# A change to a kernel

A Trainium2 kernel in raw Bass. Each change is traced through the code before it is run; then its result is given, and at the end why.

## The inputs

From the reference program:

~~~python
D_MODEL = 1024
BATCH = 1
SEQ = 1024
DEPTH = 1
N_BRANCH = 4
BW = 256
EPS = 1e-6
RWKV_HEADS = 4
RWKV_HEAD = BW // RWKV_HEADS
RWKV_DECAY_LORA = 64
RWKV_A_LORA = 64
RWKV_SHIFT_WIDTH = 3 * BW + RWKV_DECAY_LORA + RWKV_A_LORA
RWKV_LN_EPS = 64e-5
HGRN_HEADS = 4
HGRN_EXPAND = BW // HGRN_HEADS
HGRN_VHEAD = BW // HGRN_HEADS
HGRN_CHUNK = 64
RET_HEADS = 4
RET_VHEAD = BW // RET_HEADS
RET_QKHEAD = RET_VHEAD // 2
RET_QK = RET_HEADS * RET_QKHEAD
RET_CHUNK = 128
ROPE_BASE = 10000.0
LRU_BLOCKS = 4
LRU_BLOCK = BW // LRU_BLOCKS
CONV_WIDTH = 4
LRU_C = 8.0
IN_SPLITS = (
    BW, BW, BW, RWKV_DECAY_LORA, RWKV_A_LORA, BW,
    BW, BW, BW, BW,
    RET_QK, RET_QK, BW, BW,
    BW, BW,
    N_BRANCH * D_MODEL,
)
IN_WIDTH = sum(IN_SPLITS)
kernel_name = "hybrid_rwkv7_hgrn2_retnet_rglru_trunk"
~~~

The reference program's inputs, by name, type and shape:

~~~text
x: float32 [1, 1024, 1024]
c: float32 [1, 1024]
norm_g: float32 [1, 1024]
w_mod: float32 [1, 1024, 3072]
b_mod: float32 [1, 3072]
w_in: float32 [1, 1024, 7552]
rwkv_mu: float32 [1, 896]
rwkv_w0: float32 [1, 256]
rwkv_w2: float32 [1, 64, 256]
rwkv_a0: float32 [1, 256]
rwkv_a2: float32 [1, 64, 256]
rwkv_kk: float32 [1, 256]
rwkv_ka: float32 [1, 256]
rwkv_rk: float32 [1, 256]
rwkv_ln_g: float32 [1, 256]
rwkv_ln_b: float32 [1, 256]
hgrn_lb: float32 [1, 256]
hgrn_norm_g: float32 [1, 256]
ret_norm_g: float32 [1, 256]
lru_conv_w: float32 [1, 4, 256]
lru_conv_b: float32 [1, 256]
lru_wa: float32 [1, 4, 64, 64]
lru_ba: float32 [1, 256]
lru_wx: float32 [1, 4, 64, 64]
lru_bx: float32 [1, 256]
lru_lam: float32 [1, 256]
w_branch: float32 [1, 4, 256, 1024]
w_out: float32 [1, 1024, 1024]
final_g: float32 [1024]
~~~

## The kernel

This version passes the check below. Parts that the changes do not touch are left out, as marked.

~~~python
from contextlib import ExitStack
import numpy as np
import concourse.bass as bass
from concourse import mybir
F32 = mybir.dt.float32
F32R = mybir.dt.float32r
ACT = mybir.ActivationFunctionType
ALU = mybir.AluOpType
P = 128
T = 1024
D = 1024
BW = 256
KT = D // P
HALF = 512
NT = T // P
# ... lines 16 to 26 left out
PARAMS = (("c", 8), ("norm_g", 8), ("b_mod", 16), ("mu", 7), ("w0", 2), ("a0", 2), ("kk", 2), ("ka", 2),
          ("rk", 2), ("ln_g", 2), ("ln_b", 2), ("lb", 2), ("hgrn_g", 2), ("ret_g", 2), ("conv_w", 8),
          ("conv_b", 2), ("ba", 2), ("bx", 2), ("lam", 2), ("eps", 1), ("ln_eps", 1), ("gamma_c", 1))
# ... lines 30 to 61 left out
def build(nc, ins, out_d):
    x_d, w_mod_d, w_in_d, w_branch_d, w_out_d = (ins[n] for n in ("x", "w_mod", "w_in", "w_branch", "w_out"))
    with ExitStack() as ctx:
# ... lines 65 to 69 left out
        def after(s):
            counts[s.name] = counts.get(s.name, 0) + 1
            return counts[s.name]
# ... lines 73 to 78 left out
        s_hn_a_ready = sem("hn_a_ready")
# ... lines 80 to 93 left out
        s_hn_hi_ready = sem("hn_hi_ready")
# ... lines 95 to 104 left out
        s_hn_f32_ready = sem("hn_f32_ready")
        s_xn_ready = sem("xn_ready")
        s_xn_turned = sem("xn_turned")
        s_cond_wide = sem("cond_wide")
        s_gains_ready = sem("gains_ready")
# ... lines 110 to 171 left out
        s_squares_step = sem("squares_step")
# ... lines 173 to 202 left out
        s_h_ready = sem("h_ready")
        s_h_rms = sem("h_rms")
        s_out_ready = sem("out_ready")
        s_stored = [sem(f"stored{i}") for i in range(4)]
        s_vector_step = sem("vector_step")
        hn_hi_at = -(-nc.sbuf_base // 32) * 32
        hn_hi = sb("hn_hi", [P, KT, T], F32R)
# ... lines 210 to 226 left out
        small = sb("small", [P, 80])
        bank = [ctx.enter_context(nc.psum_tensor(f"bank{i}", [P, HALF], F32)) for i in range(8)]
# ... lines 229 to 231 left out
            return slots[:, i:i + 2, :]
        def pc(name, j=0):
            a = PCOL[name][0] + j
            return par[:, a:a + 1]
        def pcs(name):
            a, b = PCOL[name]
            return par[:, a:b]
        def mod_bank(quarter):
            return bank[(2, 3, 6, 7)[quarter]][:, :]
        def tb(name):
            a, b = TCOL[name]
            return tab[:, a:b]
        def st(a, n):
            return stage[:, a:a + n]
        ident, blockones = tb("ident"), tb("blockones")
        cond, ssq, rs, gs, sh = (small[:, a:a + 8] for a in (0, 8, 16, 24, 32))
# ... lines 248 to 253 stand in the diff
        mod_prod = w_raw[1][:, :, :]
        cond_wide = slot(1).rearrange("p (k c) -> p k c", c=P)
        mod4 = small[:, 76:80]
        w_mod = [slot(2 + i) for i in range(8)]
        hn_f32 = [st(HALF * i, HALF) for i in range(4)]
        scratch = st(2048, T)
        reset = st(3200, T)
        kz_tm = st(0, T).rearrange("p (i c) -> p i c", c=P)
        rope_tmp = [st(1024, HALF), st(1536, HALF)]
        ret_p = [st(2048 + 512 * i, 512).rearrange("p (h t) -> p h t", h=4) for i in range(2)]
        ret_r = st(4224, 256)
        ret_q = [st(4480, 512).rearrange("p (h t) -> p h t", h=4), st(3072, 512).rearrange("p (h t) -> p h t", h=4)]
        ret_kv = st(3584, 256)
        spent = tab[:, TCOL["perm"][0]:TCOL["decay"][1]]
        Ep = [a.rearrange("p (g t) -> p g t", t=65) for a in (st(0, 260), spent[:, 0:260])]
        a_r = st(260, 512).rearrange("p (a g t) -> p g a t", a=2, t=C)
# ... lines 270 to 321 left out
        merged_hi = [hn_hi[:, i, :] for i in range(2)]
        merged_lo = [hn_lo[:, i, :] for i in range(2)]
        xr = [over(f"xr{i}", hn_hi_at + row * (2 + i)) for i in range(4)]
        final_g = over("final_gain", hn_hi_at + row * 6)
        fin_tmp = over("fin_tmp", hn_hi_at + row * 7)
        fin_squares = over("fin_squares", hn_lo_at + row * 2)
        block = ctx.enter_context(nc.Block())
        @block.sync
        def _(sp):
            sp.dma_start(par[:, :], ins["params"]).then_inc(s_params_landed, 16)
            for i in range(NT // 2):
                sp.dma_start(slot(MERGED + i), x_d[0, i * P:(i + 1) * P, :]).then_inc(s_x_landed[i], 16)
            for half in range(2):
                for k in range(KT):
# ... lines 336 to 340 left out
                    src = w_mod_d[0, k * P:(k + 1) * P, 0:2 * D].rearrange("p (g c) -> p g c", g=2)
# ... lines 342 to 345 left out
            for i in range(NT // 2, NT):
# ... lines 347 to 380 left out
        def _(pool):
# ... lines 382 to 391 left out
            def split_y(b, j, cols, y_hi_count):
                pool.wait_ge(s_y_hi_ready, y_hi_count)
                lo = y_lo[Y_SLOT[b]][:, j, cols]
                nc.gpsimd.tensor_tensor(lo, slot(Y_SLOT[b] + j)[:, cols], y_hi[:, Y_HI[b] + j, cols].bitcast(F32),
                                        ALU.subtract).then_inc(s_y_lo_ready, 1)
            merge = 0
            for p in range(2):
                pool.wait_ge(s_w_landed[p], 16)
                if p:
                    pool.wait_ge(s_mod_pieces, len(MOD_PE[0]) + MOD_PE[1].index(4) + 1)
                    pool.wait_ge(s_mod_acc, len(MOD_DVE[0]) + MOD_DVE[1].index(5) + 1)
                for q in range(FIRST):
                    cols = slice(q * P, (q + 1) * P)
                    nc.gpsimd.tensor_copy(w4_hi[p][:, :, cols], w4_raw[p][:, :, cols]).then_inc(s_pool_step, 1)
                    pool.wait_ge(s_pool_step, after(s_pool_step))
                    nc.gpsimd.tensor_tensor(w4_lo[p][:, :, cols], w4_raw[p][:, :, cols],
                                            w4_hi[p][:, :, cols].bitcast(F32), ALU.subtract).then_inc(s_w4_ready, 1)
# ... lines 409 to 415 stand in the diff
                    pool.wait_ge(s_w_landed[p], 16 * (bi - FIRST + 2))
                    if bi > FIRST:
                        if p == 0:
                            pool.wait_ge(s_w_first_used, bi - FIRST)
                        else:
                            pool.wait_ge(s_proj_done, 2 * bi)
                    nc.gpsimd.tensor_copy(w_hi[p][:, :, :], w_raw[p][:, :, :]).then_inc(s_pool_step, 1)
                    pool.wait_ge(s_pool_step, after(s_pool_step))
                    nc.gpsimd.tensor_tensor(w_lo[p][:, :, :], w_raw[p][:, :, :],
                                            w_hi[p][:, :, :].bitcast(F32), ALU.subtract).then_inc(s_w_lo_ready, 1)
                if BULK[bi] >= MG:
                    b, m = MERGE_TILES[merge]
                    h, z = merge % 2, merge // 2
                    pool.wait_ge(s_w_branch_landed[h], 16 * (z + 1))
                    nc.gpsimd.tensor_copy(w_branch_hi[h][:, :, :], w_branch[h][:, :, :]).then_inc(s_pool_step, 1)
                    pool.wait_ge(s_pool_step, after(s_pool_step))
# ... lines 432 to 443 left out
                if BULK_AT[MG + 8 * 3 + 6] <= bi < BULK_AT[MG + 8 * 3 + 6] + 2:
# ... lines 445 to 448 left out
                    nc.gpsimd.tensor_scalar(slot(18 + j), slot(18 + j), pc("ret_g", j), None, ALU.mult)\
# ... lines 450 to 458 left out
        def _(pe):
# ... lines 460 to 484 left out
            def stream(bi, ct, banks, parts=(0, 1, 2, 3), ks=(0, 1, 2, 3)):
                for p in range(2):
                    for n in range(2):
# ... lines 488 to 492 left out
                        for k4 in ks:
                            k = 4 * p + k4
                            for q, (h, w) in enumerate(((hn_hi, w_hi), (hn_lo, w_hi), (hn_hi, w_lo))):
# ... lines 496 to 527 left out
                pe.wait_ge(s_y_lo_ready, Y_LO_COUNT[b][n])
                if mi == AHEAD:
                    pe.wait_ge(s_roots, 16)
                elif mi:
                    pe.wait_ge(s_merged, 2 * mi - 1 + n)
                o = bank[(4 if mi == AHEAD else 2) + n][:, :]
                hi, lo = y_hi[:, Y_HI[b]:Y_HI[b] + 2, n * HALF:(n + 1) * HALF], y_lo[y][:, :, n * HALF:(n + 1) * HALF]
                w_h, w_l = w_branch_hi[mi % 2], w_branch_lo[mi % 2]
                for k in range(2):
                    for q, (w, h) in enumerate(((w_h, hi), (w_h, lo), (w_l, hi))):
                        last = mm(o, w[:, k, :], h[:, k, :], start=(k == 0 and q == 0),
                                  stop=(k == 1 and q == 2))
                last.then_inc(s_br_done, 1)
                if n == 1:
                    state["merge"] += 1
                    state["after_merge"] = True
# ... lines 544 to 552 stand in the diff
                for i4 in range(4):
                    last = pe.transpose(bank[4 + u % 4][:, i4 * P:(i4 + 1) * P],
                                        slot(MERGED + 4 * n + i4)[:, k * P:(k + 1) * P], ident)
                last.then_inc(s_xn_turned, 1)
            def modulation_rows(half):
                for k in MOD_PE[half]:
                    pe.wait_ge(s_w_mod_landed[k], 16 * (half + 1))
                    for e in range(2):
                        last = mm(mod_bank(2 * half + e).rearrange("p (g c) -> p g c", g=2), cond_wide[:, k, :],
                                  w_mod[k].rearrange("p (g c) -> p g c", g=2)[:, :, 2 * e * P:2 * (e + 1) * P],
                                  start=(k == MOD_PE[half][0]), stop=False)
                    last.then_inc(s_mod_pieces, 1)
            def modulation(half):
                pe.wait_ge(s_mod_acc, len(MOD_DVE[0]) + half * len(MOD_DVE[1]))
                for e in range(2):
                    mm(mod_bank(2 * half + e).rearrange("p (g c) -> p g c", g=2), ones_wide,
# ... lines 569 to 577 left out
            def first_products(n, k, q):
                p, k4 = k // 4, k % 4
                cols = slice(q * P, (q + 1) * P)
                for z, (h, w) in enumerate(((hn_hi, w4_hi), (hn_lo, w4_hi), (hn_hi, w4_lo))):
                    last = mm(bank[q][:, :], w[p][:, k4, cols], h[:, k, n * HALF:(n + 1) * HALF],
# ... lines 583 to 588 left out
            pe.wait_ge(s_ident_landed, 16)
            warm(20)
            pe.wait_ge(s_cond_wide, 1)
            modulation_rows(0)
            modulation(0)
            pe.wait_ge(s_xn_ready, 4)
            for u in range(4):
                turn_x(u)
            warm(12)
            for k in range(2):
                hn_tile(k)
                for q in range(2):
                    if k == 0:
                        pe.wait_ge(s_w4_ready, q + 1)
                    first_products(0, k, q)
            pe.wait_ge(s_mod_read, 1)
# ... lines 605 to 611 stand in the diff
            modulation(1)
            for k in range(2, 4):
                hn_tile(k)
                for q in range(3):
                    first_products(0, k, q)
            for u in range(6, 8):
                pe.wait_ge(s_mod_read, u - 3)
                turn_x(u)
            pe.wait_ge(s_w4_ready, 4)
            for k in range(4):
                first_products(0, k, 3)
            for k in range(4, 8):
                hn_tile(k)
                for q in range(2):
                    if k == 4:
                        pe.wait_ge(s_w4_ready, 4 + q + 1)
# ... lines 628 to 636 left out
            for k in range(8):
                hn_tile(8 + k)
                for q in range(2):
                    if k == 0:
                        pe.wait_ge(s_evac, q + 1)
                    first_products(1, k, q)
                if k < 4:
                    turn_x(12 + k)
            for q in range(2, 4):
                pe.wait_ge(s_evac, q + 1)
                for k in range(8):
                    first_products(1, k, q)
            pe.wait_ge(s_tables_landed, TAB_DMAS)
            pe.wait_ge(s_lru_w_landed, 128)
            for j in range(2):
                pe.wait_ge(s_conv_ready, j + 1)
# ... lines 653 to 659 stand in the diff
                        mm(bank[q][:, :], lru_w[:, 2 * g + j, :], slot(4 + j)[:, n * HALF:(n + 1) * HALF],
                           start=True, stop=True).then_inc(s_gates_done, 1)
            project(8)
            project_part(0)
            pe.wait_ge(s_a_tanh, 1)
            for j in range(2):
                for g in range(2):
                    for n in range(2):
                        if j == 0:
                            pe.wait_ge(s_gates_ready, 4 + 2 * g + n + 1)
                        else:
                            pe.wait_ge(s_gates_ready, 8 + 2 * g + n + 1)
                        r = slice(64 * g, 64 * g + 64)
                        mm(bank[4 + 2 * g + n][:, :], wa2[r, j * P:(j + 1) * P],
                           slot(16)[r, n * HALF:(n + 1) * HALF], start=True, stop=True).then_inc(s_gates_done, 1)
                project_part(1 + j)
# ... lines 676 to 704 left out
            v_c = pair(22).rearrange("p a t -> p (a t)").rearrange("p (i c) -> p i c", i=NT)
# ... lines 706 to 713 left out
            for i in range(NT):
                ts = slice(i * P, (i + 1) * P)
                if i + 1 < NT:
# ... lines 717 to 814 left out
            def rwkv_chunk(i, c):
# ... lines 816 to 852 left out
                fill(1 if c == 0 else 4 if i + 1 < NT else 1)
            for i in range(NT):
# ... lines 855 to 884 left out
            v_b = pair(8).rearrange("p a t -> p (a t)").rearrange("p (i c) -> p i c", i=NT)
# ... lines 886 to 888 left out
            for i in range(NT):
# ... lines 890 to 898 left out
                halves = [slice(64 * hh, 64 * hh + 64) for hh in range(2)]
                for j in range(2):
                    for hh, r in enumerate(halves):
                        c0 = 320 + j * 64
                        mm(bank[6 + hh][0:64, c0:c0 + 64], zd[r, 0, j, 0:64], zd[r, 0, j, 64:128], start=True, stop=True)
                for j in range(2):
                    for nb in (0, 2):
                        for hh, r in enumerate(halves):
# ... lines 907 to 910 left out
                for j in range(2):
                    if j == 1:
                        fill(1)
                    for l in range(NLOW):
                        for nb in range(4):
                            for hh, r in enumerate(halves):
# ... lines 917 to 944 left out
                fill(5 if i + 1 < NT else 2)
# ... lines 946 to 964 left out
            def out_products(tt, n, ks):
                for k in ks:
                    for q, (m, w) in enumerate(((merged_hi, out_w_hi), (merged_lo, out_w_hi), (merged_hi, out_w_lo))):
                        last = mm(bank[(2 * tt + n) % 8][:, :], m[tt % 2][:, k * P:(k + 1) * P],
# ... lines 969 to 980 left out
            for tt in range(1, NT):
                for n in range(2):
                    if tt >= 4:
                        pe.wait_ge(s_out_read, 2 * (tt - 4) + n + 1)
                    if n == 0:
                        pe.wait_ge(s_merged_lo_ready, tt + 2)
                    out_products(tt, n, (2, 3, 4, 5, 6, 7, 0, 1)).then_inc(s_out_done, 1)
        @block.scalar
        def _(act):
            act.dma_start(ident, ins["tables"][:, 0:P]).then_inc(s_ident_landed, 16)
            def halves(n):
                return slice(n * HALF, (n + 1) * HALF)
# ... lines 993 to 995 left out
            def squares_of_x(n):
                for i in range(4 * n, 4 * n + 4):
                    act.wait_ge(s_x_landed[i], 16)
                    nc.scalar.activation(scratch, slot(MERGED + i), ACT.Square, accum_out=ssq[:, i:i + 1])\
                        .then_inc(s_squares_step, 1)
                    act.wait_ge(s_squares_step, after(s_squares_step))
                half = slice(4 * n, 4 * n + 4)
                nc.scalar.activation(rs[:, half], ssq[:, half], ACT.Sqrt, scale=1.0 / D, bias=pc("eps"))\
                    .then_inc(s_x_rms, 1)
                after(s_x_rms)
            def normalise_x(n):
                act.wait_ge(s_rs_ready, n + 1)
                for i in range(4 * n, 4 * n + 4):
                    nc.scalar.activation(slot(MERGED + i), slot(MERGED + i), ACT.Copy, scale=rs[:, i:i + 1])\
                        .then_inc(s_xn_ready, 1)
                    after(s_xn_ready)
            squares_of_x(0)
            normalise_x(0)
            def scaled(o, u):
                act.wait_ge(s_xn_turned, u + 1)
                if u < 8:
                    act.wait_ge(s_gains_ready, u // 2 + 1)
                return nc.scalar.activation(o, bank[4 + u % 4][:, :], ACT.Identity, scale=gs[:, u % 8:u % 8 + 1],
                                            bias=sh[:, u % 8:u % 8 + 1])
            def first_evac(q):
                n, ct = q // FIRST, BULK[q % FIRST]
                act.wait_ge(s_proj_done, q + 1)
# ... lines 1023 to 1029 stand in the diff
                after(s_hn_hi_ready)
            squares_of_x(1)
            for u in range(4, 8):
                scaled(hn_hi[:, u, halves(0)], u).then_inc(s_hn_hi_ready, 1)
                after(s_hn_hi_ready)
            normalise_x(1)
            act.wait_ge(s_mod_done, 4)
            first_evac(0)
            first_evac(1)
            for u in range(8, 16):
                scaled(hn_hi[:, u % 8, halves(1)], u).then_inc(s_hn_hi_ready, 1)
                after(s_hn_hi_ready)
                if u in (9, 11):
                    first_evac(2 + (u - 9) // 2)
            act.wait_ge(s_params_ready, 1)
            nc.scalar.activation(sc2, sc1, ACT.Exp, scale=-1.0).then_inc(s_params_exp, 1)
            after(s_params_exp)
# ... lines 1047 to 1050 left out
            def evac(count):
                for _ in range(count):
# ... lines 1053 to 1055 left out
                    for n in range(2):
                        act.wait_ge(s_proj_done, 2 * bi + n + 1)
                        src = bank[banks[n]][:, :]
                        if ct in (BF, BF + 1):
                            nc.scalar.activation(b_f_raw[ct - BF][:, halves(n)], src, ACT.Copy).then_inc(s_evac, 1)
                            act.wait_ge(s_evac, after(s_evac))
                        else:
                            nc.scalar.activation(slot(PROJ[ct])[:, halves(n)], src,
# ... lines 1064 to 1066 left out
            def evac_turned(ct, turned):
                bi = BULK_AT[ct]
                s0, j = TIME_MAJOR[ct]
                dst = pair(s0).rearrange("p a t -> p (a t)").rearrange("p (i c) -> p i c", i=NT)
# ... lines 1071 to 1088 left out
            for j in range(2):
                for g, bias in enumerate(("ba", "bx")):
                    for n in range(2):
                        act.wait_ge(s_gates_done, 4 * j + 2 * g + n + 1)
                        dst = slot(j) if g == 0 else slot(14 + j)
                        nc.scalar.activation(dst[:, halves(n)], bank[4 + 2 * g + n][:, :], ACT.Sigmoid,
                                             bias=pc(bias, j)).then_inc(s_gates_ready, 1)
                        after(s_gates_ready)
            for j in range(2):
# ... lines 1098 to 1100 left out
                nc.scalar.activation(slot(j), slot(j), ACT.Exp, scale=-1.0).then_inc(s_lru_a, 1)
                after(s_lru_a)
            for j in range(2):
                act.wait_ge(s_lru_q_ready, j + 1)
                nc.scalar.activation(slot(6 + j), slot(6 + j), ACT.Sqrt, scale=2.0).then_inc(s_lru_mult, 1)
# ... lines 1106 to 1111 left out
            def cast_y(b, j, cols):
                nc.scalar.activation(y_hi[:, Y_HI[b] + j, cols], slot(Y_SLOT[b] + j)[:, cols], ACT.Copy)\
                    .then_inc(s_y_hi_ready, 1)
            for j in range(2):
                for g, bias in enumerate(("w0", "a0")):
                    for n in range(2):
                        act.wait_ge(s_gates_done, 8 + 4 * j + 2 * g + n + 1)
                        dst = slot(j) if g == 0 else slot(14 + j)
                        nc.scalar.activation(dst[:, halves(n)], bank[4 + 2 * g + n][:, :], ACT.Sigmoid,
                                             bias=pc(bias, j)).then_inc(s_gates_ready, 1)
                        after(s_gates_ready)
            for j in range(2):
                act.wait_ge(s_a_kk_ready, j + 1)
                nc.scalar.activation(slot(18 + j), slot(4 + j), ACT.Square).then_inc(s_squares, 1)
# ... lines 1126 to 1133 left out
            for j in range(2):
                for n in range(2):
                    act.wait_ge(s_head_sums, 2 * j + n + 1)
                    nc.scalar.activation(slot(18 + j)[:, halves(n)], bank[4 + 2 * j + n][:, :], ACT.Sqrt)\
# ... lines 1138 to 1149 left out
            for i in range(NT):
# ... lines 1151 to 1157 left out
            def squares(src, tmp):
                for j in range(2):
                    nc.scalar.activation(slot(tmp + j), slot(src + j), ACT.Square).then_inc(s_squares, 1)
                    after(s_squares)
            def roots(tmp, turn, scale, eps):
                for j in range(2):
                    act.wait_ge(s_head_sums, 4 * turn + 2 * j + 2)
                    for n in range(2):
                        nc.scalar.activation(slot(tmp + j)[:, halves(n)], bank[4 + 2 * j + n][:, :],
                                             ACT.Sqrt, scale=scale, bias=pc(eps)).then_inc(s_roots, 1)
                        after(s_roots)
            def decays(i):
# ... lines 1170 to 1180 left out
                nc.scalar.activation(Em.rearrange("p (j c) t -> p j c t", c=2), b4, ACT.Exp, scale=-1.0)\
# ... lines 1182 to 1185 left out
            roots(16, 1, 1.0 / 64, "eps")
            for i in range(NT):
# ... lines 1188 to 1194 left out
                if i + 1 < NT:
                    decays(i + 1)
                act.wait_ge(s_a_x_ready, 6 * i + 5)
                for b in range(2):
                    nc.scalar.activation(UU[:, :, 32 * b:32 * b + 32], Ud, ACT.Copy,
                                         scale=tb("half")[:, b:b + 1]).then_inc(s_a_uu_ready, 1)
# ... lines 1201 to 1245 left out
            for j in range(2):
                act.wait_ge(s_a_bonus_read, 2 * j + 2)
                nc.scalar.activation(slot(12 + j), b_f_raw[j], ACT.Sigmoid, scale=-1.0).then_inc(s_b_k_sig, 1)
# ... lines 1249 to 1255 left out
            for i in range(NT):
                if i + 1 < NT:
# ... lines 1258 to 1286 left out
                if i + 1 < NT:
                    merge_gate()
            for n in range(2):
                for j in range(2):
                    nc.scalar.activation(slot(12 + j)[:, halves(n)], slot(14 + j)[:, halves(n)], ACT.Square)\
                        .then_inc(s_squares, 1)
                    after(s_squares)
            for n in range(2):
                for j in range(2):
                    act.wait_ge(s_head_sums, 12 + 2 * n + j + 1)
                    nc.scalar.activation(slot(12 + j)[:, halves(n)], bank[4 + 2 * j + n][:, :], ACT.Sqrt,
                                         scale=1.0 / 64, bias=pc("eps")).then_inc(s_roots, 1)
# ... lines 1299 to 1301 left out
            for q in range(4):
                act.wait_ge(s_y_ready[1], q + 1)
                cast_y(1, q % 2, halves(q // 2))
            for k in range(KT):
# ... lines 1306 to 1308 left out
                act.dma_start(gate_w[k % 4], w_mod_d[0, k * P:(k + 1) * P, 2 * D:3 * D]).then_inc(
# ... lines 1310 to 1314 left out
            act.dma_start(xr[0], x_d[0, 0:P, :]).then_inc(s_xr_landed[0], 16)
            act.dma_start(final_g, ins["final_g"].partition_broadcast(P)).then_inc(s_final_g_landed, 16)
            def split_merged(tt, ks=slice(0, KT)):
                if tt >= 2:
                    act.wait_ge(s_out_done, 2 * (tt - 1))
                nc.scalar.activation(merged_hi[tt % 2].rearrange("p (k t) -> p k t", t=P)[:, ks, :],
                                     slots[:, MERGED + ks.start:MERGED + ks.stop, tt * P:(tt + 1) * P], ACT.Copy)\
                    .then_inc(s_merged_hi_ready, 1)
                after(s_merged_hi_ready)
            act.wait_ge(s_proj_done, 2 * len(BULK))
            split_merged(0, slice(2, KT))
            act.wait_ge(s_merged, 63)
            split_merged(0, slice(0, 2))
            split_merged(1)
            for i in range(1, 4):
                act.dma_start(xr[i], x_d[0, i * P:(i + 1) * P, :]).then_inc(s_xr_landed[i], 16)
# ... lines 1331 to 1351 stand in the diff
                return slice(n * HALF, (n + 1) * HALF)
            MUL, ADD, SUB, MAX = ALU.mult, ALU.add, ALU.subtract, ALU.max
            dve.wait_ge(s_cond_ready, 1)
            nc.vector.memset(ones_wide, 1.0)
            nc.vector.tensor_copy(cond_wide, cond.unsqueeze(2).to_broadcast([P, KT, P])).then_inc(s_cond_wide, 1)
            dve.wait_ge(s_cond_wide, after(s_cond_wide))
            dve.wait_ge(s_params_landed, 16)
            lam = pcs("lam")
            nc.vector.tensor_scalar(sc3, lam, -1.0, None, MUL).then_inc(s_vector_step, 1)
            dve.wait_ge(s_vector_step, after(s_vector_step))
            nc.vector.tensor_tensor(sc1, lam, sc3, MAX).then_inc(s_params_ready, 1)
            dve.wait_ge(s_params_ready, after(s_params_ready))
            lb = pcs("lb")
            nc.vector.tensor_tensor(sc4, lb, lb, SUB).then_inc(s_params_ready, 1)
            dve.wait_ge(s_params_ready, after(s_params_ready))
            def accumulate(half, i):
# ... lines 1368 to 1372 left out
                    nc.vector.scalar_tensor_tensor(out=acc[half], in0=w_mod[k], scalar=cond[:, k:k + 1],
                                                   in1=acc[half], op0=MUL, op1=ADD).then_inc(s_mod_acc, 1)
                dve.wait_ge(s_mod_acc, after(s_mod_acc))
            def gains(quarter):
                b_mod, ks = pcs("b_mod"), slice(2 * quarter, 2 * quarter + 2)
                dve.wait_ge(s_mod_done, quarter + 1)
                nc.vector.tensor_tensor(mod_prod, mod_bank(quarter).rearrange("p (m c) -> p m c", c=P),
                                        ident.unsqueeze(1).to_broadcast([P, 4, P]), MUL).then_inc(s_mod_read, 1)
                dve.wait_ge(s_mod_read, after(s_mod_read))
                nc.vector.tensor_reduce(mod4, mod_prod, mybir.AxisListType.X, ADD).then_inc(s_vector_step, 1)
                dve.wait_ge(s_vector_step, after(s_vector_step))
                nc.vector.scalar_tensor_tensor(out=gs[:, ks], in0=mod4[:, 2:4], scalar=1.0,
                                               in1=b_mod[:, 8 + 2 * quarter:10 + 2 * quarter], op0=ADD, op1=ADD)\
                    .then_inc(s_vector_step, 1)
                nc.vector.tensor_tensor(sh[:, ks], mod4[:, 0:2], b_mod[:, ks], ADD)
                dve.wait_ge(s_vector_step, after(s_vector_step))
# ... lines 1389 to 1397 stand in the diff
            def remainder(u):
                if u < 4:
                    dve.wait_ge(s_hn_hi_ready, u + 1)
                o = (slice(None), u % 8, halves(u // 8))
                nc.vector.tensor_tensor(hn_lo[o], hn_f32[u % 4], hn_hi[o].bitcast(F32), SUB)\
                    .then_inc(s_hn_even_ready, 1)
                dve.wait_ge(s_hn_even_ready, after(s_hn_even_ready))
            def root_inverse(half):
                ks = slice(4 * half, 4 * half + 4)
                dve.wait_ge(s_x_rms, half + 1)
                nc.vector.reciprocal(rs[:, ks], rs[:, ks]).then_inc(s_rs_ready, 1)
                dve.wait_ge(s_rs_ready, after(s_rs_ready))
            for i in range(len(MOD_DVE[0])):
                accumulate(0, i)
# ... lines 1412 to 1421 stand in the diff
            for quarter in range(2, 4):
                gains(quarter)
            for u in range(4, 8):
                scaled(u)
                remainder(u)
            for u in range(8, 17):
                if u < 16:
                    scaled(u)
                if u % 2 == 1:
                    remainder(u - 1)
            dve.wait_ge(s_params_exp, 1)
            nc.vector.tensor_scalar(sc1, sc2, 2.0, None, ADD).then_inc(s_vector_step, 1)
            dve.wait_ge(s_vector_step, after(s_vector_step))
            nc.vector.reciprocal(sc1, sc1).then_inc(s_vector_step, 1)
            dve.wait_ge(s_vector_step, after(s_vector_step))
            nc.vector.tensor_tensor(sc1, sc1, sc2, MUL).then_inc(s_vector_step, 1)
# ... lines 1438 to 1465 left out
            for j in range(2):
                dve.wait_ge(s_evac, FIRST + j + 1)
                x, y = slot(j), slot(4 + j)
                nc.vector.tensor_scalar(y, x, pc("conv_w", 6 + j), pc("conv_b", j), MUL, ADD).then_inc(s_vector_step, 1)
                dve.wait_ge(s_vector_step, after(s_vector_step))
                for lag in (1, 2, 3):
                    nc.vector.scalar_tensor_tensor(out=y[:, lag:], in0=x[:, :T - lag],
                                                   scalar=pc("conv_w", 2 * (3 - lag) + j), in1=y[:, lag:],
# ... lines 1474 to 1503 left out
            for q, s in enumerate((8, 9, 10, 11, 12, 13, 16)):
# ... lines 1505 to 1510 left out
                nc.vector.scalar_tensor_tensor(out=u, in0=d, scalar=pc("mu", q), in1=u, op0=MUL, op1=ADD)\
                    .then_inc(s_a_mixed, 1)
                dve.wait_ge(s_a_mixed, after(s_a_mixed))
            for j in range(2):
                nc.vector.tensor_scalar(slot(4 + j), slot(10 + j), pc("kk", j), None, MUL).then_inc(s_a_kk_ready, 1)
                dve.wait_ge(s_a_kk_ready, after(s_a_kk_ready))
            for j in range(2):
                dve.wait_ge(s_gates_ready, 8 + 4 * (j + 1))
                a, k, ld = slot(14 + j), slot(10 + j), slot(j)
                nc.vector.tensor_scalar(slot(22 + j), a, 1.0, pc("ka", j), SUB, MUL).then_inc(s_vector_step, 1)
# ... lines 1521 to 1532 left out
            for q in range(2):
                for n in range(2):
                    dve.wait_ge(s_rot_done, 2 * q + n + 1)
                    s = slot(20 + q)[:, halves(n)]
                    nc.vector.tensor_tensor(rope_tmp[n], bank[4 + 2 * q + n][:, :], slot(17)[:, halves(n)], MUL)\
                        .then_inc(s_vector_step, 1)
                    dve.wait_ge(s_vector_step, after(s_vector_step))
                    nc.vector.tensor_tensor(s, s, slot(16)[:, halves(n)], MUL).then_inc(s_vector_step, 1)
# ... lines 1541 to 1545 left out
            def over_chunks(name):
                return tb(name).unsqueeze(1).to_broadcast([P, NT, P])
# ... lines 1548 to 1565 left out
            def key_norm(j, cols):
                n, kk = slot(18 + j)[:, cols], slot(4 + j)[:, cols]
# ... lines 1568 to 1575 left out
            for n in range(2):
                key_norm(0, halves(n))
            key_norm(1, slice(0, 256))
            for i in range(NT):
# ... lines 1580 to 1590 left out
                if i + 2 < NT:
                    ret_mask_q(i + 2)
                dve.wait_ge(s_ret_o_done, i + 1)
                nc.vector.scalar_tensor_tensor(out=ret_r, in0=ret_r, scalar=pc("gamma_c"), in1=ret_kv,
# ... lines 1595 to 1602 left out
            def normed(o, tmp, turn, gain, g, final):
                for j in range(2):
# ... lines 1605 to 1609 left out
                    nc.vector.scalar_tensor_tensor(out=slot(g + j), in0=slot(o + j), scalar=pc(gain, j),
# ... lines 1611 to 1616 left out
            def merge_half(n):
# ... lines 1618 to 1622 left out
                o = slot(MERGED + m)[:, halves(n)]
# ... lines 1624 to 1663 left out
            for i in range(NT):
# ... lines 1665 to 1740 left out
                if i + 1 < NT:
# ... lines 1742 to 1750 left out
            for j in range(2):
                for n in range(2):
                    dve.wait_ge(s_a_mean_done, 2 * j + n + 1)
                    y = slot(4 + j)[:, halves(n)]
# ... lines 1755 to 1757 left out
            for j in range(2):
                nc.vector.scalar_tensor_tensor(out=slot(8 + j), in0=slot(8 + j), scalar=pc("rk", j),
# ... lines 1760 to 1780 left out
            for j in range(2):
# ... lines 1782 to 1787 left out
                nc.vector.tensor_scalar(y, y, pc("ln_g", j), pc("ln_b", j), MUL, ADD).then_inc(s_vector_step, 1)
                dve.wait_ge(s_vector_step, after(s_vector_step))
                for n in range(2):
                    dve.wait_ge(s_a_bonus_done, 2 * j + n + 1)
                    nc.vector.tensor_tensor(q[:, halves(n)], slot(12 + j)[:, halves(n)],
# ... lines 1793 to 1827 left out
            for i in range(NT):
# ... lines 1829 to 1841 left out
                if i + 1 < NT:
# ... lines 1843 to 1850 left out
                if i + 2 < NT:
                    exponents(i + 2)
                if i + 1 < NT:
                    merge()
            dve.wait_ge(s_b_o_ready, NT)
            for j in range(2):
                nc.vector.scalar_tensor_tensor(out=slot(10 + j), in0=slot(14 + j), scalar=pc("hgrn_g", j),
                                               in1=slot(10 + j), op0=MUL, op1=MUL).then_inc(s_vector_step, 1)
                dve.wait_ge(s_vector_step, after(s_vector_step))
            for n in range(2):
                for j in range(2):
                    dve.wait_ge(s_roots, 12 + 2 * n + j + 1)
                    q, y = slot(12 + j)[:, halves(n)], slot(10 + j)[:, halves(n)]
# ... lines 1864 to 1885 left out
            for n in range(2):
                dve.wait_ge(s_gate_done, n + 1)
                nc.vector.tensor_tensor(slot(2)[:, halves(n)], slot(2)[:, halves(n)], bank[4 + n][:, :], ADD)\
                    .then_inc(s_gate_read, 1)
                dve.wait_ge(s_gate_read, after(s_gate_read))
            def split_merged(tt, ks=slice(0, KT)):
                dve.wait_ge(s_merged_hi_ready, after(s_merged_lo_ready))
                tt_hi = merged_hi[tt % 2].rearrange("p (k t) -> p k t", t=P)[:, ks, :]
                nc.vector.tensor_tensor(merged_lo[tt % 2].rearrange("p (k t) -> p k t", t=P)[:, ks, :],
                                        slots[:, MERGED + ks.start:MERGED + ks.stop, tt * P:(tt + 1) * P],
# ... lines 1896 to 1900 left out
            merge_half(1)
            split_merged(1)
            dve.wait_ge(s_final_g_landed, 16)
            for i in range(NT):
                dve.wait_ge(s_xr_landed[i % 4], 32 + 16 * (i // 4 + 1))
                for n in range(2):
                    dve.wait_ge(s_out_done, 2 * i + n + 1)
                    tmp = fin_tmp[:, halves(n)]
                    nc.vector.tensor_tensor(tmp, bank[(2 * i + n) % 8][:, :], slot(2)[:, halves(n)], MUL)\
                        .then_inc(s_out_read, 1)
                    dve.wait_ge(s_out_read, after(s_out_read))
                    nc.vector.tensor_tensor(xr[i % 4][:, halves(n)], xr[i % 4][:, halves(n)], tmp, ADD)\
                        .then_inc(s_h_ready, 1)
                    dve.wait_ge(s_h_ready, after(s_h_ready))
                if i + 2 < NT:
                    split_merged(i + 2)
# ... lines 1917 to 1925 stand in the diff
    p = np.arange(P)
    t = {}
    t["ident"] = np.eye(P)
    t["blockones"] = (p[:, None] // 64 == p[None, :] // 64)
    perm = np.zeros((P, P))
    for m in range(P):
        if m % 32 < 16:
            perm[m + 16, m] = -1
        else:
            perm[m - 16, m] = 1
    t["perm"] = perm
    lg = np.log1p(-np.exp2(-5.0 - np.arange(4)))
    head = p // 32
    i = np.arange(P)
    t["xi"] = np.exp(lg[head][:, None] * (i[None] + 1.0))
    t["zeta"] = np.exp(lg[head][:, None] * (P - 1 - i[None])) * RET_SCALE
# ... lines 1942 to 1962 left out
def kernel(**inputs):
# ... lines 1964 to 1967 left out
    def cols(v):
        return v.reshape(-1, P).T
    fields = {
        "c": cols(a["c"]), "norm_g": cols(a["norm_g"]), "b_mod": cols(a["b_mod"][0, :2 * D]), "mu": cols(a["rwkv_mu"]),
        "w0": cols(a["rwkv_w0"]), "a0": cols(a["rwkv_a0"]), "kk": cols(a["rwkv_kk"]), "ka": cols(a["rwkv_ka"]),
        "rk": cols(a["rwkv_rk"]), "ln_g": cols(a["rwkv_ln_g"]), "ln_b": cols(a["rwkv_ln_b"]), "lb": cols(a["hgrn_lb"]),
        "hgrn_g": cols(a["hgrn_norm_g"]), "ret_g": cols(a["ret_norm_g"]), "conv_w": cols(a["lru_conv_w"]),
        "conv_b": cols(a["lru_conv_b"]), "ba": cols(a["lru_ba"]), "bx": cols(a["lru_bx"]), "lam": cols(a["lru_lam"]),
        "eps": np.full((P, 1), EPS, np.float32), "ln_eps": np.full((P, 1), RWKV_LN_EPS, np.float32),
        "gamma_c": consts["gamma_c"],
    }
    arrays = {
        "x": a["x"], "w_mod": a["w_mod"], "w_in": a["w_in"], "w_branch": a["w_branch"], "w_out": a["w_out"],
        "params": np.concatenate([fields[n] for n, _ in PARAMS], 1), "wa2": np.concatenate([a["rwkv_w2"][0], a["rwkv_a2"][0]], 0),
        "lru_wa": a["lru_wa"], "lru_wx": a["lru_wx"], "b_gate": a["b_mod"][0, 2 * D:], "final_g": a["final_g"],
# ... lines 1983 to 1988 left out
    out = nc.dram_tensor("out", (1, T, D), F32, kind="ExternalOutput").ap()
# ... lines 1990 to 1992 left out
~~~

## The check

Each version is built for the chip and then run in the instruction-level simulator with its race detector on. The run must end, and the outputs must be finite and agree with the reference within bounds. A version can fail by a data race, a semaphore race, a deadlock, NaN or inf, wrong values, a read of memory that it has not written, or a refusal by the build. The simulator fills memory that was never written with NaN and refuses most reads of bytes that still belong to an earlier tile.

## Change 1, to the kernel above

~~~diff
--- before.py
+++ after.py
@@ -248,6 +248,7 @@
         sp8, omlb, lball = small[:, 40:42], small[:, 42:44], small[:, 44:46]
         sc1, sc2, sc3, sc4 = (small[:, a:a + 2] for a in (46, 48, 50, 52))
         ssq2, rs2 = small[:, 54:62], small[:, 62:70]
+        last_ssq = small[:, 76:78]
         e_last = [small[:, 72 + 2 * i:74 + 2 * i] for i in range(2)]
         acc = [slot(0), st(4224, T)]
         ones_wide = st(3072, P)
@@ -409,7 +410,7 @@
             for u in range(9, 16, 2):
                 o = (slice(None), u % 8, slice((u // 8) * HALF, (u // 8 + 1) * HALF))
                 pool.wait_ge(s_hn_hi_ready, u + 1)
-                pool.wait_ge(s_hn_f32_ready, u - 3)
+                pool.wait_ge(s_hn_f32_ready, u - 2)
                 nc.gpsimd.tensor_tensor(hn_lo[o], hn_f32[u % 4], hn_hi[o].bitcast(F32), ALU.subtract).then_inc(s_hn_odd_ready, 1)
             for bi in range(FIRST, len(BULK)):
                 for p in range(2):
@@ -544,9 +545,13 @@
             def turn_x(u):
                 n, k = u // 8, u % 8
                 if 4 <= u < 8:
-                    pe.wait_ge(s_hn_a_ready, u - 3)
+                    if u == 4:
+                        pe.wait_ge(s_hn_hi_ready, 1)
+                        pe.wait_ge(s_hn_f32_ready, 1)
+                    else:
+                        pe.wait_ge(s_hn_a_ready, u - 4)
                 elif u >= 8:
-                    pe.wait_ge(s_hn_f32_ready, u - 7)
+                    pe.wait_ge(s_hn_f32_ready, u - 6)
                     pe.wait_ge(s_hn_hi_ready, u - 3)
                 if u == 8:
                     pe.wait_ge(s_xn_ready, 8)
@@ -605,7 +610,7 @@
             pe.wait_ge(s_w4_ready, 3)
             for k in range(2):
                 first_products(0, k, 2)
-            pe.wait_ge(s_hn_a_ready, 4)
+            pe.wait_ge(s_hn_a_ready, 3)
             modulation_rows(1)
             for u in range(4, 6):
                 turn_x(u)
@@ -653,7 +658,7 @@
                 for g in range(2):
                     for n in range(2):
                         q = 4 + 2 * g + n
-                        pe.wait_ge(s_hn_f32_ready, 12)
+                        pe.wait_ge(s_hn_f32_ready, 13)
                         pe.wait_ge(s_hn_hi_ready, 16)
                         if j:
                             pe.wait_ge(s_gates_ready, 2 * g + n + 1)
@@ -1023,7 +1028,9 @@
                 nc.scalar.activation(slot(PROJ[ct])[:, halves(n)], bank[q % FIRST][:, :],
                                      ACT.Silu if ct in GATED else ACT.Copy).then_inc(s_evac, 1)
                 act.wait_ge(s_evac, after(s_evac))
-            for u in range(4):
+            scaled(hn_hi[:, 0, halves(0)], 0).then_inc(s_hn_hi_ready, 1)
+            after(s_hn_hi_ready)
+            for u in range(1, 4):
                 scaled(hn_f32[u], u).then_inc(s_hn_a_ready, 1)
                 act.wait_ge(s_hn_a_ready, after(s_hn_a_ready))
                 nc.scalar.activation(hn_hi[:, u, halves(0)], hn_f32[u], ACT.Copy).then_inc(s_hn_hi_ready, 1)
@@ -1331,21 +1338,40 @@
             for tt in range(NT):
                 if tt + 2 < NT:
                     split_merged(tt + 2)
-                act.wait_ge(s_h_ready, 2 * tt + 2)
-                nc.scalar.activation(fin_squares, xr[tt % 4], ACT.Square, accum_out=ssq2[:, tt:tt + 1])\
-                    .then_inc(s_squares_step, 1)
-                act.wait_ge(s_squares_step, after(s_squares_step))
-                nc.scalar.activation(rs2[:, tt:tt + 1], ssq2[:, tt:tt + 1], ACT.Sqrt, scale=1.0 / D, bias=pc("eps"))\
-                    .then_inc(s_h_rms, 1)
-                after(s_h_rms)
-                act.wait_ge(s_out_ready, tt + 1)
-                act.dma_start(out_d[0, tt * P:(tt + 1) * P, :], xr[tt % 4]).then_inc(s_stored[tt % 4], 16)
+                if tt < NT - 1:
+                    act.wait_ge(s_h_ready, 2 * tt + 2)
+                    nc.scalar.activation(fin_squares, xr[tt % 4], ACT.Square, accum_out=ssq2[:, tt:tt + 1])\
+                        .then_inc(s_squares_step, 1)
+                    act.wait_ge(s_squares_step, after(s_squares_step))
+                    nc.scalar.activation(rs2[:, tt:tt + 1], ssq2[:, tt:tt + 1], ACT.Sqrt, scale=1.0 / D, bias=pc("eps"))\
+                        .then_inc(s_h_rms, 1)
+                    after(s_h_rms)
+                    act.wait_ge(s_out_ready, tt + 1)
+                    act.dma_start(out_d[0, tt * P:(tt + 1) * P, :], xr[tt % 4]).then_inc(s_stored[tt % 4], 16)
+                else:
+                    sums = (last_ssq[:, 0:1], ssq2[:, tt:tt + 1])
+                    for n in range(2):
+                        act.wait_ge(s_h_ready, 2 * tt + n + 1)
+                        nc.scalar.activation(fin_squares[:, halves(n)], xr[tt % 4][:, halves(n)], ACT.Square,
+                                             accum_out=sums[n]).then_inc(s_squares_step, 1)
+                        act.wait_ge(s_squares_step, after(s_squares_step))
+                        if n == 0:
+                            nc.scalar.activation(last_ssq[:, 1:2], sums[0], ACT.Identity, scale=1.0 / D, bias=pc("eps"))\
+                                .then_inc(s_squares_step, 1)
+                            act.wait_ge(s_squares_step, after(s_squares_step))
+                    nc.scalar.activation(rs2[:, tt:tt + 1], sums[1], ACT.Sqrt, scale=1.0 / D, bias=last_ssq[:, 1:2])\
+                        .then_inc(s_h_rms, 1)
+                    after(s_h_rms)
+                    for n in range(2):
+                        act.wait_ge(s_out_ready, tt + n + 1)
+                        act.dma_start(out_d[0, tt * P:(tt + 1) * P, halves(n)], xr[tt % 4][:, halves(n)])\
+                            .then_inc(s_stored[tt % 4], 16)
                 if tt + 4 < NT:
                     act.wait_ge(s_stored[tt % 4], 16)
                     act.dma_start(xr[tt % 4], x_d[0, (tt + 4) * P:(tt + 5) * P, :]).then_inc(
                         s_xr_landed[tt % 4], 16)
             for i in range(4):
-                act.wait_ge(s_stored[i], 32)
+                act.wait_ge(s_stored[i], 32 if i < 3 else 48)
         @block.vector
         def _(dve):
             def halves(n):
@@ -1389,9 +1415,12 @@
                 nc.vector.tensor_tensor(gs[:, ks], gs[:, ks], pcs("norm_g")[:, ks], MUL).then_inc(s_gains_ready, 1)
                 dve.wait_ge(s_gains_ready, after(s_gains_ready))
             def scaled(u):
-                dve.wait_ge(s_hn_hi_ready, u + 1)
+                if u:
+                    dve.wait_ge(s_hn_hi_ready, u + 1)
                 if u >= 12 and u % 2:
                     dve.wait_ge(s_hn_odd_ready, (u - 13) // 2 + 1)
+                if u == 0:
+                    dve.wait_ge(s_xn_turned, 1)
                 nc.vector.tensor_scalar(hn_f32[u % 4], bank[4 + u % 4][:, :], gs[:, u % 8:u % 8 + 1],
                                         sh[:, u % 8:u % 8 + 1], MUL, ADD).then_inc(s_hn_f32_ready, 1)
                 dve.wait_ge(s_hn_f32_ready, after(s_hn_f32_ready))
@@ -1412,10 +1441,12 @@
                 if i == 1:
                     root_inverse(0)
             dve.wait_ge(s_ident_landed, 16)
-            for quarter in range(2):
-                gains(quarter)
+            gains(0)
+            scaled(0)
+            remainder(0)
+            gains(1)
             for i in range(len(MOD_DVE[1])):
-                if i < 4:
+                if 0 < i < 4:
                     remainder(i)
                 accumulate(1, i)
             root_inverse(1)
@@ -1917,9 +1948,11 @@
                 dve.wait_ge(s_h_rms, i + 1)
                 nc.vector.reciprocal(rs2[:, i:i + 1], rs2[:, i:i + 1]).then_inc(s_vector_step, 1)
                 dve.wait_ge(s_vector_step, after(s_vector_step))
-                nc.vector.scalar_tensor_tensor(out=xr[i % 4], in0=xr[i % 4], scalar=rs2[:, i:i + 1],
-                                               in1=final_g, op0=MUL, op1=MUL).then_inc(s_out_ready, 1)
-                dve.wait_ge(s_out_ready, after(s_out_ready))
+                for cols in ((slice(0, D),) if i + 1 < NT else (halves(0), halves(1))):
+                    nc.vector.scalar_tensor_tensor(out=xr[i % 4][:, cols], in0=xr[i % 4][:, cols],
+                                                   scalar=rs2[:, i:i + 1], in1=final_g[:, cols], op0=MUL, op1=MUL)\
+                        .then_inc(s_out_ready, 1)
+                    after(s_out_ready)
 TAB_DMAS = 48
 def shape_tables():
     f = np.float32
~~~

### Trace

1. Hunks in order.
- `last_ssq = small[:, 76:78]`: new name over columns 76 and 77, inside `mod4 = small[:, 76:80]`.
- Pool: wait on `s_hn_f32_ready` from `u - 3` to `u - 2`.
- PE `turn_x`: u=4 waits `s_hn_hi_ready` 1 and `s_hn_f32_ready` 1; u=5..7 wait `s_hn_a_ready` `u - 4`; u≥8 waits `s_hn_f32_ready` `u - 6`.
- PE: `s_hn_a_ready` 4 to 3 before `modulation_rows(1)`.
- PE LRU gates: `s_hn_f32_ready` 12 to 13.
- ACT: u=0 writes `hn_hi[:, 0, 0:512]` straight from `bank[4]`; the loop runs u=1..3.
- ACT tail: tile 7 is squared and stored in halves; `s_squares_step`, `s_h_ready`, `s_out_ready`, `s_stored[3]` to 48.
- DVE `scaled`: u=0 drops the `s_hn_hi_ready` wait and waits `s_xn_turned` 1; it reads `bank[4]`, writes `hn_f32[0]`.
- DVE order: `gains(0)`, `scaled(0)`, `remainder(0)`, `gains(1)`.
- DVE tail: tile 7 scaled in halves; the self-wait on `s_out_ready` is dropped for every tile.

2. Counts of `s_hn_f32_ready`. Before, `scaled(u)` gave u−3 for u=4..15. Now `scaled(0)` gives 1, and `scaled(u)` gives u−2, ending at 13. Pool at u=9 needs `scaled(9)`, count 7 = 9−2; u=15 needs 13. `turn_x(8)` overwrites `bank[4]`, last read by `scaled(4)`, count 2 = 8−6; `turn_x(15)` needs `scaled(11)`, 9 = 15−6. The gates wait 13 is `scaled(15)`. All three shifts match.

3. Counts of `s_hn_a_ready`. ACT increments for u=1,2,3, giving 1,2,3. `turn_x(5)` overwrites `bank[5]`, read by ACT u=1, and waits 1; `turn_x(7)` waits 3. The wait before `modulation_rows(1)` is 3, the last increment. `turn_x(4)` overwrites `bank[4]`: `s_hn_hi_ready` 1 covers ACT's read and `s_hn_f32_ready` 1 covers DVE's. These overwrites are ordered behind their readers.

4. The two readers of `bank[4]` at u=0. ACT's `scaled` runs `act.wait_ge(s_xn_turned, 1)` and `act.wait_ge(s_gains_ready, 1)`, then `activation(o, bank[4 + u % 4][:, :], ACT.Identity, ...)` over 128 partitions and 512 columns. DVE ends `gains(0)` with `dve.wait_ge(s_gains_ready, 1)`, then `scaled(0)` runs `dve.wait_ge(s_xn_turned, 1)` and `tensor_scalar(hn_f32[0], bank[4][:, :], ...)`, the same partitions and columns. Does anything put one read behind the other? For u=4..15 the line `dve.wait_ge(s_hn_hi_ready, u + 1)` does: the increment hangs on ACT's read of that bank. It now stands under `if u:`, so u=0 skips it. ACT waits on no DVE count later than `s_gains_ready` 1, which precedes `scaled(0)`. The first DVE wait on `s_hn_hi_ready` 1 is in `remainder(0)`, after the read. Both engines are released by the same two counts, `s_gains_ready` 1 and `s_xn_turned` 1. The Trainium skill, "PSUM — Partial Sum Buffer", states that a ScalarE read and a VectorE read of one bank and quadrant at once collide, raise an error and mostly return wrong data. This is a PSUM bank conflict that no schedule orders.

5. Can the new DVE order deadlock before that point? `scaled(0)` needs `turn_x(0)`, which follows `modulation(0)` and `s_xn_ready` 4. `modulation(0)` needs `s_mod_acc` at `len(MOD_DVE[0])`, and `normalise_x(0)` needs `s_rs_ready` 1; both come from DVE lines ahead of `gains(0)`. `remainder(0)` needs `s_hn_hi_ready` 1, which needs only gains 1 and turn 1. `gains(1)` needs `s_mod_done` 2; its increment lies in lines left out, in `modulation(0)` by the call order. PE's later `s_mod_read` 1 comes from `gains(0)`. The body of `hn_tile` is left out. The printed waits form no cycle, so the run reaches step 4's reads.

6. `remainder(0)` reads `hn_f32[0]`, now written by DVE and closed by `dve.wait_ge(s_hn_f32_ready, after(...))`, and `hn_hi[:, 0, ...]`, closed by `s_hn_hi_ready` 1. It stays the first increment of `s_hn_even_ready`, and remainders 1..3 follow as 2..4. `sh[:, 0:2]` is written without an increment, but the later `gs` product waits a step and carries `s_gains_ready`, on which DVE waits before `scaled(0)`. ACT writing F32R from PSUM is the operand form of u=4..15, with a static SBUF output.

7. `modulation(1)` writes quarters 2 and 3 into `bank[6]` and `bank[7]`, read by ACT at u=2 and u=3; `s_hn_a_ready` 3 covers both. `gains(1)` reads `bank[3]`, and `first_products(0, k, 3)` follows `s_mod_read` 4 at u=7. Those edges survive the reorder.

8. `last_ssq` over `mod4`. DVE last reads `mod4` in `gains(3)`. ACT writes column 76 after `act.wait_ge(s_h_ready, 15)`, an increment from a far later DVE instruction. Column 76 is written through `accum_out` before the Identity reads it, with the `s_squares_step` wait between; column 77 is written by the Identity and waited on before the Sqrt takes it as bias. `e_last` covers 72..75 and does not overlap. The value is sqrt(sum1/1024 + sum0/1024 + eps), the full mean. Whether the second `accum_out` starts from zero: consecutive calls into `ssq` columns depend on the same property, and the Trainium skill does not say more. Left slightly open.

9. Tile 7 against DVE. ACT's first Square reads `xr[3][:, 0:512]` at `s_h_ready` 15 while DVE adds into columns 512..1023, disjoint. DVE's scaling follows `s_h_rms` 8, after both Squares. `s_out_ready` counts 1..7 for tiles 0..6, then 8 and 9; ACT waits `7 + 0 + 1` = 8 and 9. `s_stored[3]`: tile 3 gives 16, waited on before the reload, and the halves bring 32 and 48; the only later wait is 48, the full sum. The others end at 32.

10. The dropped `dve.wait_ge(s_out_ready, ...)`. The scaling of tile i writes `xr[i % 4]` and reads `rs2[:, i]` and `final_g`. The next DVE work writes `fin_tmp`, `xr[(i + 1) % 4]`, `merged_lo` (through `split_merged`) and `rs2[:, i + 1]`, all different bytes. DVE returns to `xr[i % 4]` at tile i+4 after `s_xr_landed`, whose DMA follows `s_stored` 16, which follows `s_out_ready` i+1. The two halves of tile 7 write disjoint columns. That chain carries the order the self-wait gave.

11. Weighing. The counts of steps 2, 3 and 9 agree, no cycle shows, and the tail closes. One fault stands: ACT and DVE read all of `bank[4]` at u=0 with no semaphore between them, on every schedule, early in the run and ahead of any tail effect. Both accesses are reads, so a detector that flags only write hazards would let it through; the check names a PSUM bank conflict among its races. The forecast is a data race on `bank[4]` between ACT's Identity and DVE's `tensor_scalar`.

Verdict before the run: it fails with a data race (chance of passing: 22 in 100).

### Result

The version failed with a data race.

~~~text
PsumBankConflict: PSUM bank conflict (core 0): DVE READ(bank4) and the earlier Activation READ(bank4) both use PSUM bank 4, partitions 0-31, and nothing orders them: the earlier instruction is Activation instruction #12 and engine DVE is only synchronized with Activation instructions through #11.
Prior Instruction I-8903 : ACT Activation wait:S[gains_ready]>=1 out=[dt.float32r@hn_hi_set:[[8192, 128], [1, 512]]] in=[dt.float32@bank4_set:[[512, 128], [1, 512]], dt.float32@small_set+32:[[80, 128], [1, 1]], dt.float32@small_set+24:[[80, 128], [1, 1]], 0] func=ActivationFunctionType.Identity  update:S[hn_hi_ready]++1
Current Instruction I-9912 : DVE TensorScalarPtr wait:S[xn_turned]>=1 out=[dt.float32@stage_set:[[5508, 128], [1, 512]]] in=[dt.float32@bank4_set:[[512, 128], [1, 512]], dt.float32@small_set+24:[[80, 128], [1, 1]], dt.float32@small_set+32:[[80, 128], [1, 1]]] op0=AluOpType.mult reverse0=False op1=AluOpType.add reverse1=False apply_transpose=False is_tensor_scalar_addr=False is_scalar_tensor_tensor=False is_tensor_tensor_scan=False negate_second_output=False  update:S[hn_f32_ready]++1
~~~

## Trying a fix

Step 4 found this fault: Activation instruction #12, I-8903, and DVE's I-9912 both read bank4, and DVE is synchronized only through #11. A repair must supply the missing edge: `s_hn_hi_ready` 1, which I-8903 itself increments, before DVE's read.

~~~diff
--- before.py
+++ after.py
@@ -1416,6 +1416,5 @@
                 dve.wait_ge(s_gains_ready, after(s_gains_ready))
             def scaled(u):
-                if u:
-                    dve.wait_ge(s_hn_hi_ready, u + 1)
+                dve.wait_ge(s_hn_hi_ready, u + 1)
                 if u >= 12 and u % 2:
                     dve.wait_ge(s_hn_odd_ready, (u - 13) // 2 + 1)
~~~

With the wait unconditional, `scaled(0)` reads `bank[4]` only after the ACT read that raises `s_hn_hi_ready` to 1. No new cycle appears: that ACT instruction needs only `s_xn_turned` 1 and `s_gains_ready` 1, and `remainder(0)` already needed the same count. No count shifts, and `turn_x(4)` still waits for both readers. The remaining risk is a fault that the early stop hid, in the left-out lines or in the halved tile 7; the printed edges there close. Chance of passing: 91 in 100.

The patched version passed the check.

The patched version passed, which confirms the missing edge and the whole tail of the change in the simulator; it was not run on a chip. The patch cures the fault and keeps DVE as second reader of `bank[4]`. It gives up only the overlap of the two reads at u=0. ACT could wait on `s_hn_f32_ready` 1 before its own read instead (not run), so the try's sentence that a repair must put `s_hn_hi_ready` 1 before DVE's read was too strong: either order of the two reads would do. `dve.wait_ge(s_xn_turned, 1)` is now redundant. No hunk was tested alone.

## Why change 1 failed

The rule comes from the Trainium skill, "PSUM — Partial Sum Buffer": two engines may not touch one bank and quadrant at once, reads against reads included. In the passing kernel ACT alone read the turned banks for u=0..3, and the unconditional wait put DVE's read behind ACT's for u=4..15.

A chip would be harmed whenever the reads overlap: the same page reports a collision error and mostly wrong read data. Overlap is likely, as the same two counts release both engines (not run).

The trace in hindsight. Step 4 decided it, by the true cause. A statement of step 11 is false: it says that the check names a PSUM bank conflict among its races, but the section on the check lists a data race and a semaphore race and names no bank conflict. The doubt of step 11, whether two reads count as a conflict, is settled by the message. Step 5 rested on left-out lines for `s_mod_done` 2 and `hn_tile`; the patched version keeps the order `gains(0)`, `scaled(0)`, `remainder(0)`, `gains(1)` and ran to the end, so no deadlock lies there. It also keeps the shifted counts of steps 2 and 3 and the tail of steps 8 to 10, and the check accepts them. Step 8 left open whether each `accum_out` starts from zero; the outputs agree with the reference in the simulator, which settles nothing about the chip. No second fault showed.

To carry over. When a raw Bass change brings a second engine to a PSUM bank and quadrant, for a read or a write, or puts a wait under a condition such as `if u:`, trace the waits that remain, the excluded trip included. Check that one access starts only after the other has completed, by a wait on its increment or by a chain of waits that leads back to its completion; a shared wait on the producer does not order ScalarE against VectorE.
